# A change to a kernel

A Trainium2 kernel in Tile for eight cores. Each change is traced through the code before it is run; then its result is given, and at the end why.

## The inputs

From the reference program:

~~~python
D_MODEL = 2048
BATCH = 1
SEQ = 256
DEPTH = 1
PLE_DIM = 256
ATTN_HEADS = 8
ATTN_HEAD_DIM = 128
ATTN_BLOCK = 128
MLSTM_HEADS = 4
MLSTM_QK_DIM = 128
MLSTM_V_DIM = 256
MLSTM_CHUNK = 64
CONV_WIDTH = 4
ATTN_WIDTH = ATTN_HEADS * ATTN_HEAD_DIM
MLSTM_QK_WIDTH = MLSTM_HEADS * MLSTM_QK_DIM
MLSTM_WIDTH = MLSTM_HEADS * MLSTM_V_DIM
MIX_WIDTH = ATTN_WIDTH + MLSTM_WIDTH
D_FF = -(-8 * D_MODEL // (3 * 256)) * 256
IN_WIDTHS = (ATTN_WIDTH, ATTN_WIDTH, ATTN_WIDTH, ATTN_HEADS,
             MLSTM_QK_WIDTH, MLSTM_QK_WIDTH, MLSTM_WIDTH, MLSTM_HEADS, MLSTM_HEADS, MLSTM_WIDTH)
IN_COLS = sum(IN_WIDTHS)
EPS = 1e-6
kernel_name = 'fox_mlstm_parallel_hybrid_block'
_first_inputs = setup_float32
_narrow_inputs = setup_float32
~~~

The reference program's inputs, by name, type and shape, before any split over the cores:

~~~text
x: bfloat16 [1, 256, 2048]
p: bfloat16 [1, 1, 256, 256]
w_norm_mix: bfloat16 [1, 2048]
w_in: bfloat16 [1, 2048, 6160]
fox_f_bias: bfloat16 [1, 8]
q_norm_w: bfloat16 [1, 128]
k_norm_w: bfloat16 [1, 128]
mlstm_conv_w: bfloat16 [1, 4, 1024]
mlstm_conv_b: bfloat16 [1, 1024]
mlstm_i_bias: bfloat16 [1, 4]
mlstm_f_bias: bfloat16 [1, 4]
mlstm_out_norm_w: bfloat16 [1, 1024]
w_out: bfloat16 [1, 2048, 2048]
w_norm_ffn: bfloat16 [1, 2048]
w_ffn_gate: bfloat16 [1, 2048, 5632]
w_ffn_up: bfloat16 [1, 2048, 5632]
w_ffn_down: bfloat16 [1, 5632, 2048]
w_norm_ple: bfloat16 [1, 2048]
w_ple_gate: bfloat16 [1, 2048, 2048]
w_ple_proj: bfloat16 [1, 256, 2048]
w_ple_post_norm: bfloat16 [1, 2048]
~~~

## The kernel

This version passes the check below.

~~~python
import concourse.bass as bass
from concourse import mybir
from concourse.replica_groups import get_cc_xor_peer_info, get_hbm_peer
BF = mybir.dt.bfloat16
F32 = mybir.dt.float32
ALU = mybir.AluOpType
ACTF = mybir.ActivationFunctionType
AX = mybir.AxisListType
GROUPS = [list(range(8))]
EPS = 1e-6
QS = 128 ** -0.5
BIG = 1e30
D = 2048
NFF = 704
def input_shard_spec():
    c = ("core_a", "core_b", "hbm")
    q = ("hbm", "core_a", "core_b")
    pair = ("core_a", "core_b")
    return {
        "x": (None, None, "hbm"),
        "w_norm_mix": (None, "hbm"),
        "w_in": (None, "hbm", None),
        "fox_f_bias": (None, c),
        "mlstm_i_bias": (None, pair),
        "mlstm_f_bias": (None, pair),
        "mlstm_out_norm_w": (None, c),
        "w_out": (None, None, q),
        "w_norm_ffn": (None, q),
        "w_ffn_gate": (None, None, c),
        "w_ffn_up": (None, None, c),
        "w_ffn_down": (None, c, None),
        "w_norm_ple": (None, q),
        "w_ple_gate": (None, None, q),
        "w_ple_proj": (None, None, q),
        "w_ple_post_norm": (None, q),
    }
class InOrder:
    def __init__(self, tc, eng):
        self.tc, self.eng, self.last, self.on = tc, eng, None, True
    def __getattr__(self, name):
        fn = getattr(self.eng, name)
        def call(*a, **k):
            one = fn(*a, **k)
            ins = getattr(one, "ins", None)
            if ins is not None:
                if self.on and self.last is not None:
                    self.tc.add_manual_dep(ins, self.last, mybir.DependencyInfo(mybir.DependencyClass.NoSync,
                                                                                mybir.DependencyReason.DATA))
                self.last = ins.name
            return one
        return call
def kernel(tc, ins, outs):
    nc = tc.nc
    out = outs[0][0]
    V, A, PE, GP, SP = nc.vector, nc.scalar, nc.tensor, nc.gpsimd, nc.sync
    with tc.sbuf_pool(name="sb", bufs=1) as sb, tc.sbuf_pool(name="wk", bufs=2) as wk, tc.sbuf_pool(name="ov", bufs=1) as ov, \
            tc.psum_pool(name="ps", bufs=5) as ps, tc.psum_pool(name="pq", bufs=1) as pq, tc.psum_pool(name="pt", bufs=2) as pt:
        def T(name, shape, dt=F32):
            return sb.tile(shape, dt, name=name)
        def O(name, kb, shape, dt=F32):
            return ov.tile(shape, dt, name=name, offset=int(kb * 1024))
        def P(name, shape=(128, 512), dt=F32):
            return ps.tile(list(shape), dt, name=name, tag="acc")
        def PQ(name, shape=(128, 512), dt=F32):
            return pq.tile(list(shape), dt, name=name, tag="own")
        def PT(name, shape, dt=BF):
            return pt.tile(list(shape), dt, name=name, tag="tp")
        mm = PE.matmul
        tsl = [slice(0, 128), slice(128, 256)]
        rvg = T("rvg", [128, 8])
        rvq = [T(f"rvq{t}", [128, 2, 1, 128]) for t in range(2)]
        rvc = T("rvc", [128, 6, 128])
        rvm = [T("rvm0", [128, 2, 128])[:], rvc[:, 0:2, :]]
        rvv = [T("rvv0", [128, 3, 128])[:], rvc[:, 3:6, :]]
        rvo = [T("rvo0", [128, 1, 128])[:], rvc[:, 2:3, :]]
        m1 = [T(f"m1{h}", [128, 256], BF) for h in range(2)]
        e1 = [T(f"e1{h}", [128, 8, 256], BF) for h in range(2)]
        m2 = [T(f"m2{h}", [128, 258 + 4 * h], BF) for h in range(2)]
        e2 = [T(f"e2{h}", [128, 8, 258 + 4 * h], BF) for h in range(2)]
        m3 = [T(f"m3{h}", [128, 8, 256], BF) for h in range(2)]
        e3 = [e1[h][:, :, 0:256] for h in range(2)]
        m4 = [T(f"m4{h}", [128, 258 + 2 * h], BF) for h in range(2)]
        m5 = [T(f"m5{h}", [128, 256], BF) for h in range(2)]
        shared = [rvg[:]] + [r[:] for r in rvq + e1 + e2] + [rvm[0], rvv[0], rvo[0], rvc[:]]
        with tc.collective(replica_groups=GROUPS, shared_outs=shared, sems=24) as cc:
            body(tc, ins, out, T, O, P, PQ, PT, wk, cc, rvg, rvq, rvc, rvm, rvv, rvo, m1, e1, m2, e2, m3, e3, m4, m5)
def body(tc, ins, out, T, O, P, PQ, PT, wk, cc, rvg, rvq, rvc, rvm, rvv, rvo, m1, e1, m2, e2, m3, e3, m4, m5):
    nc = tc.nc
    GP, SP = nc.gpsimd, nc.sync
    V, A, PE = (InOrder(tc, e) for e in (nc.vector, nc.scalar, nc.tensor))
    mm = PE.matmul
    tsl = [slice(0, 128), slice(128, 256)]
    def swap(i, dst, src, ns=1500):
        for arm in tc.SwitchCoreId([mybir.EngineType.Pool]):
            pr = get_hbm_peer(arm.pa)
            cc.remote_dma(dst, src, remote_sem=cc.sems[i], pid=pr.peer_pid, routing_id=pr.peer_routing_id,
                          dma_engine_mask=pr.peer_dma_mask)
        cc.wait_inc(cc.sems[i], 16, acquire=[dst], expected_ns=ns)
    hist = []
    NOSYNC = mybir.DependencyInfo(mybir.DependencyClass.NoSync, mybir.DependencyReason.DATA)
    SYNC = mybir.DependencyInfo(mybir.DependencyClass.Sync, mybir.DependencyReason.DATA)
    def bulk(dst, src, after=None, depth=4):
        one = SP.dma_start(out=dst, in_=src)
        if hist:
            tc.add_manual_dep(one.ins, hist[-1], NOSYNC)
        if len(hist) >= depth:
            tc.add_manual_dep(one.ins, hist[-depth], SYNC)
        if after is not None:
            tc.add_manual_dep(one.ins, after, SYNC)
        hist.append(one.ins.name)
    warm = T("warm", [128, 128], BF)
    with tc.high_priority():
        V.memset(warm[:], 0.0)
    wu = P("wu")
    def warmup(n):
        for _ in range(n):
            mm(wu[:, 0:128], warm[:], warm[:], start=True, stop=True)
    xsrc = ins["x"][0].rearrange("(t p) d -> p t d", p=128)
    x = O("x", 24, [128, 2, 1024], BF)
    prm = T("prm", [8, 128], BF)
    bias = T("bias", [128, 3], BF)
    prm2 = T("prm2", [12, 128], BF)
    SP.dma_start(out=x[:, 0, :], in_=xsrc[:, 0, :])
    nc.scalar.dma_start(out=prm[:], in_=ins["w_norm_mix"][0].rearrange("(k p) -> k p", p=128))
    nc.scalar.dma_start(out=x[:, 1, :], in_=xsrc[:, 1, :])
    pid = SP.partition_id()
    j2 = pid // 2
    pidA = nc.scalar.partition_id()
    bA, oA = (pidA + 1) % 2, pidA % 2
    gcols = (pidA // 2) * 2 + bA, pidA // 2 + 12, pidA // 2 + 8, pidA
    pidV = nc.vector.partition_id()
    bV = (pidV + 1) % 2
    nc.scalar.preload_act_table_set("natural_log_exp_and_others")
    wsrc = ins["w_in"][0].rearrange("(k p) c -> p k c", p=128)
    wb = {}
    woff = {"aq": 0, "ak": 4, "mq": 8, "mk": 10, "mv": 12, "av": 16, "mo": 20}
    wg = T("wg", [128, 8, 16], BF)
    def load_in(nm, off, n, parts, **how):
        wb[nm] = O("w_" + nm, woff[nm], [128, 8, n], BF)
        m = 8 // parts
        for i in range(parts):
            bulk(wb[nm][:, i * m:(i + 1) * m, :], wsrc[:, i * m:(i + 1) * m, bass.ds(off, n)], **how)
    load_in("aq", j2 * 256, 256, 2)
    for i, goff in enumerate((3072, 5128)):
        SP.dma_start(out=wg[:, :, 8 * i:8 * i + 8], in_=wsrc[:, :, goff:goff + 8])
    load_in("ak", j2 * 256 + 1024, 256, 2)
    load_in("mq", j2 * 128 + 3080, 128, 2)
    load_in("mk", j2 * 128 + 3592, 128, 2)
    load_in("mv", j2 * 256 + 4104, 256, 2)
    load_in("av", j2 * 256 + 2048, 256, 2, depth=3)
    pin = T("pin", [128, 2, 256], BF)
    wpp = T("wpp", [128, 2, 256], BF)
    wo = T("wo", [128, 16, 256], BF)
    wosrc = ins["w_out"][0].rearrange("(k p) c -> p k c", p=128)
    rows = T("rows", [128, 3, 256], BF)
    gsrc = ins["w_ffn_gate"][0].rearrange("(k p) c -> p k c", p=128)
    usrc = ins["w_ffn_up"][0].rearrange("(k p) c -> p k c", p=128)
    wgu = []
    for c0, n in ((0, 384), (384, 320)):
        wgu.append(T(f"wgu{len(wgu)}", [128, 16, 2, n], BF))
    def load_gu(i, k):
        c0, n = ((0, 384), (384, 320))[i]
        dep = 4 if i == 0 else 3 if k < 4 else 6
        ks = slice(k, k + 2) if i else slice(k % 8 * 2 + k // 8, k % 8 * 2 + k // 8 + 3, 2)
        bulk(wgu[i][:, ks, 0, :], gsrc[:, ks, c0:c0 + n], depth=dep)
        bulk(wgu[i][:, ks, 1, :], usrc[:, ks, c0:c0 + n], depth=dep)
    def load_row(i, nm):
        bulk(rows[:, i, :], ins[nm][0:1, :].partition_broadcast(128), depth=4 if i == 0 else 7)
    ident = T("ident", [128, 128])
    with tc.high_priority():
        GP.memset(ident[:], 1.0)
        GP.affine_select(ident[:], ident[:], pattern=[[-1, 128]], compare_op=ALU.is_equal, fill=0.0, base=0,
                         channel_multiplier=1)
    identb = T("identb", [128, 128], BF)
    V.tensor_copy(identb[:], ident[:])
    ones = T("ones", [128, 128])
    V.memset(ones[:], 1.0)
    onesb = T("onesb", [128, 128], BF)
    V.memset(onesb[:], 1.0 / 128)
    onecb = T("onecb", [128, 1], BF)
    V.memset(onecb[:], 1.0)
    zrow = T("zrow", [128, 128])
    V.memset(zrow[:], 0.0)
    epsc = T("epsc", [128, 1])
    V.memset(epsc[:], EPS)
    nhalf = T("nhalf", [128, 8])
    V.memset(nhalf[:], -0.5)
    peer = T("peer", [128, 1])
    V.tensor_copy(peer[:], zrow[:, bass.ds(bV, 1)])
    pidG = GP.partition_id()
    hdG = (pidG // 2) * 128
    for s_ in range(2):
        GP.dma_start(out=prm2[2 + 4 * s_:6 + 4 * s_, :], in_=ins["mlstm_conv_w"][0][:, bass.ds(hdG + 512 * s_, 128)])
        GP.dma_start(out=prm2[10 + s_:11 + s_, :], in_=ins["mlstm_conv_b"][0:1, bass.ds(hdG + 512 * s_, 128)])
    GP.dma_start(out=prm2[0:1, :], in_=ins["q_norm_w"][0:1, :])
    GP.dma_start(out=prm2[1:2, :], in_=ins["k_norm_w"][0:1, :])
    maskp = T("maskp", [128, 128])
    GP.memset(maskp[:], 0.0)
    GP.affine_select(maskp[:], maskp[:], pattern=[[1, 128]], compare_op=ALU.is_ge, fill=BIG, base=0,
                     channel_multiplier=-1)
    maskb = T("maskb", [128, 128], BF)
    GP.memset(maskb[:], 0.0)
    GP.affine_select(maskb[:], maskb[:], pattern=[[-1, 128]], compare_op=ALU.is_ge, fill=-BIG, base=0,
                     channel_multiplier=1)
    up = T("up", [128, 2, 259], BF)
    GP.memset(up[:], 0.0)
    GP.dma_start(out=bias[:, 0:1], in_=ins["fox_f_bias"][0:1, 0:1].partition_broadcast(128))
    GP.dma_start(out=bias[:, 1:2], in_=ins["mlstm_f_bias"][0:1, 0:1].partition_broadcast(128))
    GP.dma_start(out=bias[:, 2:3], in_=ins["mlstm_i_bias"][0:1, 0:1].partition_broadcast(128))
    uext = T("uext", [128, 256], BF)
    nuext = T("nuext", [128, 256], BF)
    GP.memset(uext[:], 1.0)
    GP.affine_select(uext[:, 0:128], uext[:, 0:128], pattern=[[1, 128]], compare_op=ALU.is_ge, fill=0.0, base=0,
                     channel_multiplier=-1)
    onw = T("onw", [128, 128], BF)
    GP.dma_start(out=onw[:], in_=ins["mlstm_out_norm_w"][0:1, :].partition_broadcast(128))
    warmup(24)
    prp = PT("prp", [128, 33])
    PE.transpose(prp[:, 0:8], prm[0:8, :], identb[0:8, 0:8])
    wcol = T("wcol", [128, 8])
    V.tensor_copy(wcol[:], prp[:, 0:8])
    sg = T("sg", [128, 2, 4])
    ssx = sg[:, :, 3:4]
    for t in range(2):
        A.activation(m3[t][:, 0:4, :].rearrange("p a b -> p (a b)"), x[:, t, :], ACTF.Square, accum_out=sg[:, t, 3:4])
    xhi = O("xhi", 28, [128, 8, 256], BF)
    xlo = O("xlo", 32, [128, 8, 256], BF)
    xt = []
    for t in range(2):
        tp = PT("xt", [128, 8, 128])
        for k in range(8):
            PE.transpose(tp[:, k, :], x[:, t, k * 128:(k + 1) * 128], identb[:])
        if t == 0:
            warmup(4)
            for i in range(2):
                c = slice(4 * i, 4 * i + 4)
                V.tensor_tensor(xhi[:, c, tsl[0]], tp[:, c, :], wcol[:, c].rearrange("p (k o) -> p k o", o=1).to_broadcast([128, 4, 128]), ALU.mult)
        else:
            for k in range(8):
                A.activation(xhi[:, k, tsl[1]], tp[:, k, :], ACTF.Copy, scale=wcol[:, k:k + 1])
        for k in range(8):
            V.scalar_tensor_tensor(xlo[:, k, tsl[t]], tp[:, k, :], wcol[:, k:k + 1], xhi[:, k, tsl[t]], ALU.mult, ALU.subtract)
    xs = T("xs", [128, 2, 256], BF)
    wgs = T("wgs", [128, 8, 4], BF)
    for i, c_ in enumerate(gcols):
        A.copy(wgs[:, :, i:i + 1], wg[:, :, bass.ds(c_, 1)])
    A.copy(xs[:], x[:, :, bass.ds(pidA // 2 * 256, 256)])
    V.tensor_scalar(nuext[:], uext[:], -1.0, None, op0=ALU.mult)
    go = T("go", [128, 2, 1])
    def proj_gates():
        gp = P("gp")
        for xx in (xhi, xlo):
            if xx is xlo:
                yield
            for t in range(2):
                for k in range(8):
                    mm(gp[:, 4 * t:4 * t + 4], xx[:, k, tsl[t]], wgs[:, k, :], start=(t == 0 and xx is xhi and k == 0),
                       stop=(t == 1 and xx is xlo and k == 7))
        gpv = gp[:, 0:8].rearrange("p (t c) -> p t c", t=2)
        V.tensor_copy(sg[:, :, 0:3], gpv[:, :, 0:3])
        swap(0, rvg[:], sg[:].rearrange("p t c -> p (t c)"))
        V.tensor_copy(go[:], gpv[:, :, 3:4])
    scol = T("scol", [128, 2, 2])
    emsx, rstd = scol[:, 0, :], scol[:, 1, :]
    cb = [T(f"cb{t}", [128, 8, 128]) for t in range(2)]
    psq = {}
    psm, psp, psv, pso = ([c[:, a:b, :] for c in cb] for a, b in ((0, 2), (2, 3), (3, 7), (7, 8)))
    def proj_qk(t, i):
        nm = ("aq", "ak")[i]
        if i == 0:
            psq[t] = (P, PQ)[t]("p_qk", [128, 2, 2, 128])
        p_ = psq[t]
        for xx in (xhi, xlo):
            for h in range(2):
                for k in range(8):
                    mm(p_[:, i, h, :], wb[nm][:, k, h * 128:(h + 1) * 128], xx[:, k, tsl[t]],
                       start=(i == 0 and h == 0 and xx is xhi and k == 0), stop=(i == 1 and h == 1 and xx is xlo and k == 7))
                if i == 1 and h == 1 and xx is xlo:
                    s_ = wk.tile([128, 2, 1, 128], F32, name="sq_")
                    if t == 0:
                        A.copy(s_[:], p_[:, :, bass.ds(bA, 1), :])
                    else:
                        V.tensor_copy(s_[:], p_[:, :, bass.ds(bV, 1), :])
                    swap(1 + 4 * t, rvq[t][:], s_[:])
                    o_ = psq[t] = wk.tile([128, 2, 1, 128], F32, name="oq_")
                    A.copy(o_[:], p_[:, :, bass.ds(oA, 1), :])
                yield
    def proj_mqk(t):
        p_ = P("p_mqk", [128, 2, 128])
        for i, nm in enumerate(("mq", "mk")):
            for k in range(8):
                mm(p_[:, i, :], wb[nm][:, k, :], xhi[:, k, tsl[t]], start=(k == 0), stop=(k == 7))
            if i == 1:
                s_ = psm[t]
                A.copy(s_, p_[:])
                if t == 0:
                    swap(2, rvm[0], s_)
            yield
    def proj_v(t):
        p_ = P("p_v", [128, 2, 2, 128])
        for i, nm in enumerate(("mv", "av")):
            for k in range(8):
                mm(p_[:, i, :, :].rearrange("p h c -> p (h c)"), xhi[:, k, tsl[t]], wb[nm][:, k, :], start=(k == 0), stop=(k == 7))
                if k == 3:
                    yield
            if i == 1:
                b_ = psv[t].rearrange("p (a b o) c -> p a b o c", a=2, o=1)
                for n_, at in ((0, bA), (1, oA)):
                    A.activation(b_[:, n_], p_[:, :, bass.ds(at, 1), :], ACTF.Copy, scale=rstd[:, t:t + 1])
                if t == 0:
                    swap(3, rvv[0], psv[0][:, 0:3, :])
            yield
    def proj_o(t):
        p_ = P("p_o", [128, 2, 128])
        for k in range(8):
            mm(p_[:].rearrange("p h c -> p (h c)"), xhi[:, k, tsl[t]], wb["mo"][:, k, :], start=(k == 0), stop=(k == 7))
            if k == 3:
                yield
        A.copy(psp[t], p_[:, bass.ds(bA, 1), :])
        if t == 0:
            swap(4, rvo[0], psp[0])
        A.copy(pso[t], p_[:, bass.ds(oA, 1), :])
        yield
    pc = T("pc", [128, 12])
    wqs = T("wqs", [128, 1])
    hcb = T("hcb", [128, 2])
    dg = T("dg", [128, 8, 128], BF)
    def params():
        prp2 = PT("prp2", [128, 33])
        PE.transpose(prp2[:, 0:12], prm2[:], identb[0:12, 0:12])
        A.copy(pc[:], prp2[:, 0:12])
        V.tensor_scalar(wqs[:], pc[:, 0:1], QS, None, op0=ALU.mult)
        V.tensor_scalar(hcb[:], pc[:, 10:12], -1.0, None, op0=ALU.mult)
        for j in range(8):
            if j < 3:
                A.activation(dg[:, j, :], identb[:], ACTF.Copy, scale=pc[:, 2 + j:3 + j])
            else:
                V.tensor_scalar(dg[:, j, :], identb[:], pc[:, 2 + j:3 + j], None, op0=ALU.mult)
    msx = T("msx", [128, 2])
    nrstd = T("nrstd", [128, 2])
    gt = T("gt", [128, 2, 3])
    sh, sl_ = T("sh", [128, 2, 2], BF), T("sl_", [128, 2, 2], BF)
    gh, gl = T("gh", [128, 2, 3], BF), T("gl", [128, 2, 3], BF)
    def split(hi, lo, src):
        V.tensor_copy(hi, src)
        V.tensor_tensor(lo, src, hi, ALU.subtract)
    tmp = {}
    def gates():
        rv = rvg[:].rearrange("p (t c) -> p t c", t=2)
        V.tensor_tensor(msx[:].rearrange("p (t c) -> p t c", c=1), ssx, rv[:, :, 3:4], ALU.add)
        V.tensor_scalar(msx[:], msx[:], 1.0 / D, EPS, op0=ALU.mult, op1=ALU.add)
        lnx = T("lnx", [128, 2])
        A.activation(lnx[:], msx[:], ACTF.Ln)
        A.activation(rstd, lnx[:], ACTF.Exp, scale=-0.5)
        gs_ = tmp["gsum"] = T("gsum", [128, 2, 3])
        V.tensor_tensor(gs_[:, :, 0:1], go[:], rv[:, :, 0:1], ALU.add)
        V.tensor_tensor(gs_[:, :, 1:3], sg[:, :, 1:3], rv[:, :, 1:3], ALU.add)
        V.tensor_scalar(emsx, msx[:], EPS, None, op0=ALU.mult)
    def gates2():
        gs_ = tmp["gsum"]
        split(sh[:], sl_[:], scol[:])
        for t in range(2):
            V.scalar_tensor_tensor(gt[:, t, :], gs_[:, t, :], rstd[:, t:t + 1], bias[:], ALU.mult, ALU.add)
        V.tensor_scalar(nrstd[:], rstd, -1.0, None, op0=ALU.mult)
        gab = T("gab", [128, 2, 2])
        A.activation(gab[:], gt[:, :, 0:2], ACTF.Abs)
        gex = T("gex", [128, 2, 2])
        A.activation(gex[:], gab[:], ACTF.Exp, scale=-1.0)
        gln = T("gln", [128, 2, 2])
        A.activation(gln[:], gex[:], ACTF.Ln, bias=1.0)
        V.scalar_tensor_tensor(gt[:, :, 0:2], gt[:, :, 0:2], 0.0, gln[:], ALU.min, ALU.subtract)
        split(gh[:], gl[:], gt[:])
    def spread(dst, his, los, j, rhs, start, stop):
        for one in (his, los):
            mm(dst, bc(one[:, j[0], j[1]:j[1] + 1]), rhs, start=(start and one is his), stop=(stop and one is los))
    def bc(ap):
        return ap.to_broadcast([128, 128])
    rrow = T("rrow", [128, 128])
    acol = T("acol", [128, 2])
    mrow = T("mrow", [128, 256])
    enm = T("enm", [128, 256])
    enc = T("enc", [128, 2])
    wt = [T("wt0", [128, 1, 128]), T("wt1", [128, 2, 128])]
    def rowscale():
        rrp = tmp["rrp"] = P("rrp")
        for t in range(2):
            spread(rrp[:, tsl[t]], sh, sl_, (1, t), identb[:], True, True)
    ftot = T("ftot", [128, 3])
    def mgates(t):
        ap_ = P("arp")
        a, fr = ap_[:, 0:128], ap_[:, 128:256]
        spread(a, gh, gl, (t, 1), nuext[:, 0:128], True, False)
        spread(a, gh, gl, (t, 2), identb[:], False, True)
        spread(fr, gh, gl, (t, 1), uext[:, 0:128], True, True)
        for one in (gh, gl):
            mm(ap_[:, 256:257], uext[:, 0:128], one[:, t, 1:2], start=(one is gh), stop=(one is gl))
        V.tensor_tensor(acol[:, t:t + 1], gt[:, t, 2:3], ap_[:, 256:257], ALU.subtract)
        tmp["ar", t] = ap_
        mr = mrow[:, tsl[t]]
        if t == 0:
            V.tensor_tensor_scan(mr, a, zrow[:], 0.0, ALU.max, ALU.max)
        else:
            V.tensor_tensor_scan(mr, a, ftot[:, 0:1].to_broadcast([128, 128]), ftot[:, 1:2], ALU.max, ALU.max)
        V.tensor_tensor(wt[t][:, t, :], mr, maskp[:], ALU.add)
        V.tensor_tensor(enm[0:1, tsl[t]], fr[0:1, :], mr[0:1, :], ALU.add)
    def mtotal():
        V.tensor_copy(ftot[:, 0:1], tmp["ar", 0][:, 255:256])
        V.tensor_tensor(ftot[:, 1:2], ftot[:, 0:1], mrow[:, 127:128], ALU.add)
        V.tensor_tensor(ftot[:, 2:3], ftot[:, 0:1], acol[:, 0:1], ALU.add)
    def mgates2(t):
        mr = mrow[:, tsl[t]]
        ap_ = tmp["ar", t]
        A.activation(wt[t][:, t, :], wt[t][:, t, :], ACTF.Exp, scale=-1.0, bias=acol[:, t:t + 1])
        A.activation(enm[0:1, tsl[t]], enm[0:1, tsl[t]], ACTF.Exp, scale=-1.0)
        if t == 1:
            A.activation(wt[1][:, 0, :], mr, ACTF.Exp, scale=-1.0, bias=ftot[:, 2:3])
    def menm(t):
        ap_ = tmp["ar", t]
        mm(ap_[:, 260:261], enm[0:1, tsl[t]], ones[0:1, 0:1], start=True, stop=True)
        V.tensor_copy(enc[:, t:t + 1], ap_[:, 260:261])
    def f32(m, c):
        return m[..., c:c + 2].bitcast(F32)
    qk = T("qk", [128, 2, 256])
    def qkn1(t):
        qr = tmp["qr", t] = wk.tile([128, 2, 128], F32, name="qr")
        V.tensor_tensor(qr[:].rearrange("p i (o c) -> p i o c", o=1), psq[t][:], rvq[t][:], ALU.add)
        tmp["gate"] = V.last
        sq = wk.tile([128, 2, 128], BF, name="sq")
        A.activation(sq[:], qr[:], ACTF.Square)
        tmp["sq", t] = sq
    def qkn1b(t):
        sq = tmp["sq", t]
        qp = tmp["qp", t] = P("qp", [128, 2, 128])
        for i in range(2):
            spread(qp[:, i, :], sh, sl_, (0, t), identb[:], True, False)
            mm(qp[:, i, :], onesb[:], sq[:, i, :], start=False, stop=True)
    def qkn2(t):
        qr, qp = tmp["qr", t], tmp["qp", t]
        rq = wk.tile([128, 2, 128], F32, name="rq")
        A.activation(rq[:], qp[:], ACTF.Ln)
        A.activation(rq[:], rq[:], ACTF.Exp, scale=-0.5)
        yield
        for i in range(2):
            V.scalar_tensor_tensor(qk[:, i, tsl[t]], qr[:, i, :], wqs[:] if i == 0 else pc[:, 1:2], rq[:, i, :],
                                   ALU.mult, ALU.mult)
    vm = T("vm", [128, 2, 257], BF)
    V.memset(vm[:, :, 256:257], 1.0)
    va = T("va", [128, 2, 128], BF)
    def v_sum(t):
        b_ = psv[t]
        V.tensor_tensor(vm[:, t, 0:128], b_[:, 0, :], rvv[t][:, 2, :], ALU.add)
        V.tensor_tensor(vm[:, t, 128:256], b_[:, 2, :], rvv[t][:, 0, :], ALU.add)
        V.tensor_tensor(va[:, t, :], b_[:, 3, :], rvv[t][:, 1, :], ALU.add)
    atn = {}
    def lg1(t):
        n = 128 * (t + 1)
        lp = tmp["lp", t] = P("lp")
        spread(lp[:, 0:n], gh, gl, (0, 0), nuext[:, 0:n], True, False)
        if t == 1:
            spread(lp[:, 128:256], gh, gl, (1, 0), nuext[:, 0:128], False, False)
        mm(lp[:, t * 128:n], identb[:], maskb[:], start=False, stop=False)
        yield
        mm(lp[:, 0:n], qk[:, 0, tsl[t]], qk[:, 1, 0:n], start=False, stop=True)
    def lg2(t):
        n = 128 * (t + 1)
        lp = tmp["lp", t]
        nmx = wk.tile([128, 1], F32, name="nmx")
        V.tensor_reduce(nmx[:], lp[:, 0:n], axis=AX.X, op=ALU.max, negate=True)
        pr = wk.tile([128, 256], F32, name="pr")
        rs = wk.tile([128, 1], F32, name="rs")
        A.activation(pr[:, 0:n], lp[:, 0:n], ACTF.Exp, bias=nmx[:], accum_out=rs[:])
        tmp["pr", t] = pr, rs
    def lg3(t):
        n = 128 * (t + 1)
        pr, rs = tmp["pr", t]
        V.reciprocal(rs[:], rs[:])
        pb = wk.tile([128, 256], BF, name="pb")
        V.tensor_scalar(pb[:, 0:n], pr[:, 0:n], rs[:], None, op0=ALU.mult)
        atn[t] = pb
    def attn_pt(t):
        pb = atn[t]
        ptt = PT("ptt", [128, 2, 128])
        for s in range(t + 1):
            PE.transpose(ptt[:, s, :], pb[:, s * 128:(s + 1) * 128], identb[:])
        pbt = wk.tile([128, 2, 128], BF, name="pbt")
        V.tensor_copy(pbt[:, 0:t + 1, :], ptt[:, 0:t + 1, :])
        atn[t] = pbt
    def attn_pv(t):
        pbt = atn[t]
        op = P("op")
        for s in range(t + 1):
            mm(op[:, 0:128], va[:, s, :], pbt[:, s, :], start=(s == 0), stop=(s == t))
        yield
        A.copy(m1[t][:, 0:128], op[:, 0:128])
    mqk = T("mqk", [128, 2, 256], BF)
    st = [T("st0", [128, 1, 128], BF), T("st1", [128, 2, 128], BF)]
    def cv1(t):
        us = wk.tile([128, 2, 128], F32, name="us")
        V.tensor_tensor(us[:], psm[t], rvm[t], ALU.add)
        V.tensor_tensor(up[:, :, 3 + 128 * t:131 + 128 * t], us[:], (tmp["rrp"][:, 0:128] if t == 0 else rrow[:]).rearrange("p (o c) -> p o c", o=1).to_broadcast([128, 2, 128]), ALU.mult)
        if t == 0:
            V.tensor_copy(rrow[:], tmp["rrp"][:, 128:256])
    def cvz(t):
        zp = tmp["zp", t] = P("zp", [128, 2, 128])
        for i in range(2):
            for j in range(4):
                mm(zp[:, i, :], dg[:, 4 * i + j, :], up[:, i, j + 128 * t:j + 128 * t + 128], start=(j == 0), stop=(j == 3))
    def cv2(t):
        zp = tmp["zp", t]
        th = tmp["th", t] = wk.tile([128, 2, 128], F32, name="th")
        for i in range(2):
            A.activation(th[:, i, :], zp[:, i, :], ACTF.Exp, scale=-1.0, bias=hcb[:, i:i + 1])
        V.tensor_scalar(th[:], th[:], 1e18, None, op0=ALU.min)
        A.activation(th[:], th[:], ACTF.Ln, bias=1.0)
        A.activation(th[:], th[:], ACTF.Exp, scale=-1.0)
    def cv3(t):
        zp, th = tmp["zp", t], tmp["th", t]
        for i in range(2):
            V.scalar_tensor_tensor(mqk[:, i, tsl[t]], zp[:, i, :], pc[:, 10 + i:11 + i], th[:, i, :], ALU.add, ALU.mult)
    def scores(t):
        sp = P("sp", [128, 2, 128])
        for s in range(t + 1):
            mm(sp[:, s, :], mqk[:, 1, tsl[s]], mqk[:, 0, tsl[t]], start=True, stop=True)
        V.scalar_tensor_tensor(st[t][:], sp[:, 0:t + 1, :], QS, wt[t][:], ALU.mult, ALU.mult)
    def nd1(t):
        nd = tmp["nd", t] = P("nd")
        for s in range(t + 1):
            mm(nd[:, 0:257], st[t][:, s, :], vm[:, s, :], start=(s == 0), stop=(s == t))
    def nd2(t):
        nd = tmp["nd", t]
        hd = tmp["hd", t] = wk.tile([128, 8], F32, name="hd")
        hsq = wk.tile([128, 256], F32, name="hsq", tag="junk")
        V.tensor_scalar(hd[:, 0:1], nd[:, 256:257], -1.0, enc[:, t:t + 1], op0=ALU.mult, op1=ALU.max)
        V.tensor_tensor(hd[:, 1:2], nd[:, 256:257], hd[:, 0:1], ALU.max)
        V.scalar_tensor_tensor(hd[:, 2:3], hd[:, 1:2], EPS, hd[:, 1:2], ALU.mult, ALU.mult)
        A.activation(hsq[:], nd[:, 0:256], ACTF.Square, accum_out=hd[:, 3:4])
        A.activation(hd[:, 4:5], hd[:, 3:4], ACTF.Ln, scale=1.0 / 256, bias=hd[:, 2:3])
        A.activation(hd[:, 5:6], hd[:, 4:5], ACTF.Exp, scale=-0.5)
        tmp["exp", t] = A.last
    def nd3(t):
        nd, hd = tmp["nd", t], tmp["hd", t]
        g = tmp["g", t] = wk.tile([128, 128], BF, name="g")
        V.scalar_tensor_tensor(g[:], nd[:, 128:256], hd[:, 5:6], tmp["mog", t][:], ALU.mult, ALU.mult)
    def og1(t):
        mog = tmp["mog", t] = wk.tile([128, 128], F32, name="mog")
        V.tensor_tensor(mog[:].rearrange("p (o c) -> p o c", o=1), pso[t], rvo[t], ALU.add)
    def og2(t):
        mog = tmp["mog", t]
        A.activation(mog[:], mog[:], ACTF.Exp, scale=nrstd[:, t:t + 1])
    def og3(t):
        mog = tmp["mog", t]
        V.tensor_scalar(mog[:], mog[:], 1e18, None, op0=ALU.min)
        A.activation(mog[:], mog[:], ACTF.Ln, bias=1.0)
        A.activation(mog[:], mog[:], ACTF.Exp, scale=-1.0)
    def og4(t):
        mog = tmp["mog", t]
        V.tensor_tensor(mog[:], mog[:], onw[:], ALU.mult)
    def mout(t):
        gT = PT("gT", [128, 128])
        PE.transpose(gT[:], tmp["g", t][:], identb[:])
        V.tensor_copy(m1[t][:, 128:256], gT[:])
    er = T("er", [128, 2, 256])
    def ebranch():
        ptp = PT("ptp", [128, 2, 256])
        for t in range(2):
            for k in range(2):
                PE.transpose(ptp[:, k, tsl[t]], pin[:, t, k * 128:(k + 1) * 128], identb[:])
        pT = T("pT", [128, 2, 256], BF)
        A.copy(pT[:], ptp[:])
        yield
        for t in range(2):
            ep = P("ep")
            for k in range(2):
                mm(ep[:, 0:256], pT[:, k, tsl[t]], wpp[:, k, :], start=(k == 0), stop=(k == 1))
            A.copy(er[:, t, :], ep[:, 0:256])
            junk2 = wk.tile([128, 256], F32, name="junk2", tag="junk")
            A.activation(junk2[:], er[:, t, :], ACTF.Square, accum_out=f32(m2[1], 258 + 2 * t))
    def bcast(i, dst, src):
        raw = mybir.dt.uint16
        cc.remote_dma_broadcast_einops(dst.bitcast(raw), src.bitcast(raw), remote_sem=cc.sems[9 + i], repeat="R p f -> S p R f")
        cc.wait_inc(cc.sems[9 + i], 16, acquire=[dst])
    def a2a(i, dst, src):
        n_ = cc.remote_dma_broadcast_einops(dst, src[:], remote_sem=cc.sems[9 + i], rearrange="R p S f -> S p R f")
        cc.wait_inc(cc.sems[9 + i], n_, acquire=[dst])
    def kslot(e, k):
        kb = k // 2
        return e[:, (kb % 4) * 2 + kb // 4, (k % 2) * 128:(k % 2) * 128 + 128]
    def qblk(r):
        return (r % 2) * 4 + r // 2
    def stat(name, ap, cnt, n_, act_=False, after=None):
        r = T(name, [128, n_])
        V.tensor_scalar(r[:], ap, 1.0 / cnt, EPS, op0=ALU.mult, op1=ALU.add)
        if act_:
            A.activation(r[:], r[:], ACTF.Ln)
            A.activation(r[:], r[:], ACTF.Exp, scale=-0.5)
        else:
            one = GP.tensor_tensor(r[:], r[:], nhalf[:, 0:n_], ALU.pow)
            if after is not None:
                tc.add_manual_dep(one.ins, after.ins.name, NOSYNC)
        return r
    x2 = T("x2", [128, 2, 256])
    x2h = T("x2h", [128, 2, 256], BF)
    x2l = T("x2l", [128, 2, 256], BF)
    rb = T("rb", [128, 2, 128])
    def half_out(h):
        e = e1[h]
        for c in ((slice(0, 128), slice(128, 256)) if h == 0 else (slice(0, 256),)):
            pa = tmp["pa", h, c.start] = PQ("pa") if c.start == 0 else P("pa")
            mm(pa[:, c], identb[:], xs[:, h, c], start=True, stop=False)
            for b in range(2):
                for r in range(8):
                    mm(pa[:, c], e[:, r, tsl[b]], wo[:, 8 * b + r, c], start=False, stop=(b == 1 and r == 7))
                if b == 0:
                    yield
            yield
    def send_x2a():
        xw = tmp["xwa"] = wk.tile([128, 128], BF, name="xwa", bufs=1)
        V.tensor_tensor(xw[:], tmp["pa", 0, 0][:, 0:128], rows[:, 0, 0:128], ALU.mult)
        A.copy(x2[:, 0, 0:128], tmp["pa", 0, 0][:, 0:128])
        yield
        tp = PT("tp2", [128, 256])
        PE.transpose(tp[:, 0:128], xw[:], identb[:])
        V.tensor_copy(m2[0][:, 0:128], tp[:, 0:128])
        bcast(2, e2[0][:, :, 0:128], m2[0][:, 0:128])
    def send_x2b():
        xw = wk.tile([128, 128], BF, name="xwb", bufs=1)
        V.tensor_tensor(xw[:], tmp["pa", 0, 128][:, 128:256], rows[:, 0, 128:256], ALU.mult)
        A.copy(x2[:, 0, 128:256], tmp["pa", 0, 128][:, 128:256])
        junk3 = wk.tile([128, 256], F32, name="junk3", tag="junk")
        A.activation(junk3[:], x2[:, 0, :], ACTF.Square, accum_out=f32(m2[0], 256))
        yield
        tp = PT("tp2", [128, 256])
        PE.transpose(tp[:, 0:128], xw[:], identb[:])
        V.tensor_copy(m2[0][:, 128:256], tp[:, 0:128])
        bcast(13, e2[0][:, :, 128:258], m2[0][:, 128:258])
    def send_x2(h):
        pa = tmp["pa", h, 0]
        tail = send_norm(pa[:, 0:256], rows[:, 0, :], m2[h], True)
        yield
        tail()
        bcast(2 + h, e2[h][:], m2[h][:])
    def keep_x2(h):
        pa = tmp["pa", h, 0]
        A.copy(x2[:, h, :], pa[:, 0:256])
        V.tensor_copy(x2h[:, h, :], x2[:, h, :])
        V.tensor_tensor(x2l[:, h, :], x2[:, h, :], x2h[:, h, :], ALU.subtract)
    def send_norm(src, wrow, m, split=False):
        xw = wk.tile([128, 256], BF, name="xw")
        V.tensor_tensor(xw[:], src, wrow, ALU.mult)
        junk3 = wk.tile([128, 256], F32, name="junk3", tag="junk")
        A.activation(junk3[:], src, ACTF.Square, accum_out=f32(m, 256))
        def tail():
            tp = PT("tp2", [128, 256])
            for i in range(2):
                PE.transpose(tp[:, i * 128:(i + 1) * 128], xw[:, i * 128:(i + 1) * 128], identb[:])
            V.tensor_copy(m[:, 0:256], tp[:])
        if split:
            return tail
        tail()
    def rowstat(name, e, after=None):
        s = wk.tile([128, 1], F32, name="s_" + name)
        V.tensor_reduce(s[:], f32(e, 256), axis=AX.XY, op=ALU.add)
        return stat(name, s[:], D, 1, after=after)
    act = O("act", 24, [128, 2, 6, 128], BF)
    rh, rl = T("rh", [128, 2, 1], BF), T("rl", [128, 2, 1], BF)
    def gu_scale(h):
        r2 = rowstat(f"r2{h}", e2[h])
        split(rh[:, h, :], rl[:, h, :], r2[:])
    def gu_scale2(h):
        rp = P("rp")
        spread(rp[:, 0:128], rh, rl, (h, 0), identb[:], True, True)
        V.tensor_copy(rb[:, h, :], rp[:, 0:128])
    rs3 = T("rs3", [128, 3])
    def stats_b():
        V.tensor_reduce(rs3[:], e2[1][:, :, 256:262].bitcast(F32).rearrange("p r c -> p c r"), axis=AX.X, op=ALU.add)
        V.tensor_scalar(rs3[:, 0:1], rs3[:, 0:1], 1.0 / D, EPS, op0=ALU.mult, op1=ALU.add)
        V.tensor_scalar(rs3[:, 1:3], rs3[:, 1:3], 4.0 / D, 4.0 * EPS, op0=ALU.mult, op1=ALU.add)
        GP.tensor_tensor(rs3[:], rs3[:], nhalf[:, 0:3], ALU.pow)
    def stats_use():
        split(rh[:, 1, :], rl[:, 1, :], rs3[:, 0:1])
    def eweight(t):
        V.scalar_tensor_tensor(er[:, t, :], er[:, t, :], rs3[:, 1 + t:2 + t], rows[:, 2, :], ALU.mult, ALU.mult)
    EO = [*range(0, 16, 2), *range(1, 16, 2)]
    def gu_head(h):
        e = e2[h]
        EV, OD = EO[0:8], EO[8:16]
        units = [(j, i, ks) for j in range(3) for i in range(2) for ks in (EV, OD)]
        if h == 0:
            first = [u for u in units if u[1] == 0 and u[2] is EV]
            units = first + [u for u in units if u not in first]
        for j, i, ks in units:
            if ks is EV and i == 0:
                tmp["gu", j] = P("gu", [128, 2, 128])
            for k in ks:
                mm(tmp["gu", j][:, i, :], wgu[0][:, k, i, j * 128:(j + 1) * 128], kslot(e, k), start=(k == 0), stop=(k == 15))
            yield
    def gu_gs(h, j):
        gs = tmp["gs", j] = wk.tile([128, 2, 128], F32, name="gs", bufs=3)
        V.tensor_tensor(gs[:], tmp["gu", j][:], rb[:, h:h + 1, :].to_broadcast([128, 2, 128]), ALU.mult)
    def gu_silu(j):
        sl = tmp["sl", j] = wk.tile([128, 128], F32, name="sl")
        A.activation(sl[:], tmp["gs", j][:, 0, :], ACTF.Silu)
    def gu_act(h, j):
        V.tensor_tensor(act[:, h, j, :], tmp["sl", j][:], tmp["gs", j][:, 1, :], ALU.mult)
    def gu_last(h):
        e = e2[h]
        w = wgu[1][:].rearrange("p k i c -> p k (i c)")
        gs = wk.tile([128, 5, 128], F32, name="gs5", bufs=1)
        sl = wk.tile([128, 3, 128], F32, name="sl3", bufs=1)
        LO, HI = range(8), range(8, 16)
        units = [(i, ks) for i in range(5) for ks in (LO, HI)]
        units.insert(1, units.pop(4))
        gus = {}
        for n, (i, ks) in enumerate(units):
            i0, i1 = (0, 2) if i < 2 else (2, 5)
            if i0 not in gus:
                gus[i0] = P("gu", [128, i1 - i0, 128])
            gu = gus[i0]
            for k in ks:
                mm(gu[:, i - i0, :], w[:, k, i * 128:(i + 1) * 128], kslot(e, k), start=(k == 0), stop=(k == 15))
            yield
            if n != 4 and n != 9:
                continue
            V.tensor_tensor(gs[:, i0:i1, :], gu[:], rb[:, h:h + 1, :].to_broadcast([128, i1 - i0, 128]), ALU.mult)
            if i0 == 0:
                A.activation(sl[:, 0:2, :], gs[:, 0:2, :], ACTF.Silu)
            else:
                A.activation(sl[0:64, 2, :], gs[0:64, 2, :], ACTF.Silu)
        lo, hi = slice(0, 64), slice(64, 128)
        for n, (gp_, gi, up_, ui) in enumerate(((lo, 0, hi, 2), (hi, 0, lo, 3), (lo, 1, hi, 3), (hi, 1, lo, 4), (lo, 2, hi, 4))):
            V.tensor_tensor(act[gp_, h, 3 + n // 2, :], sl[gp_, gi, :], gs[up_, ui, :], ALU.mult)
    def gu_whole(h):
        yield from gu_head(h)
        yield from gu_last(h)
    def down(h, c):
        dp = P("dp")
        for j in range(6):
            kk = 128 if j < 5 else 64
            mm(dp[:], act[0:kk, h, j, :], wd[0:kk, j, c * 512:(c + 1) * 512], start=(j == 0), stop=(j == 5))
        b = c // 2
        j0 = 2 * (c % 2)
        dst = m3[h][:].rearrange("p (j b) f -> p b j f", b=2)[:, b, j0:j0 + 2, :]
        src = dp[:].rearrange("p (j f) -> p j f", j=2)
        if c % 2 == 0:
            A.copy(dst, src)
        else:
            V.tensor_copy(dst, src)
    def down_piece(p):
        blocks = ((0, 0, 4), (1, 0, 3), (1, 3, 4))
        dps = [P("dp") for _ in blocks]
        def part(i, js):
            b, s0, s1 = blocks[i]
            n = (s1 - s0) * 128
            for j in js:
                kk = 128 if j < 5 else 64
                src = wd[0:kk, j, b * 1024:(b + 1) * 1024].rearrange("q (s f) -> q s f", f=256)[:, s0:s1, p * 128:(p + 1) * 128]
                mm(dps[i][:, 0:n].rearrange("q (s f) -> q s f", f=128), act[0:kk, 1, j, :], src, start=(j == 0), stop=(j == 5))
        if p == 0:
            for i in range(3):
                part(i, range(3))
        for i, (b, s0, s1) in enumerate(blocks):
            part(i, range(3, 6) if p == 0 else range(6))
            n = (s1 - s0) * 128
            dp = dps[i]
            dst = m3[1][:].rearrange("p (j b) f -> p b j f", b=2)[:, b, s0:s1, p * 128:(p + 1) * 128]
            src = dp[:, 0:n].rearrange("q (s f) -> q s f", f=128)
            if i == 1:
                A.copy(dst, src)
            else:
                V.tensor_copy(dst, src)
        a2a((5, 10)[p], e3[1][:, :, p * 128:(p + 1) * 128], m3[1][:, :, p * 128:(p + 1) * 128])
    x3 = T("x3", [128, 2, 256])
    ss3 = T("ss3", [128, 2])
    def x3_piece(p):
        c = slice(p * 128, (p + 1) * 128)
        o = p * 130
        xp = P("xp")
        mm(xp[:, 0:128], identb[:], x2h[:, 1, c], start=True, stop=False)
        mm(xp[:, 0:128], identb[:], x2l[:, 1, c], start=False, stop=False)
        for r in range(8):
            mm(xp[:, 0:128], identb[:], e3[1][:, r, c], start=False, stop=(r == 7))
        xw = wk.tile([128, 128], BF, name="xw3")
        V.tensor_tensor(xw[:], xp[:, 0:128], rows[:, 1, c], ALU.mult)
        junk = wk.tile([128, 128], F32, name="junk4", tag="junk")
        A.activation(junk[:], xp[:, 0:128], ACTF.Square, accum_out=f32(m4[1], o + 128))
        yield
        tp = PT("tp3", [128, 128])
        PE.transpose(tp[:], xw[:], identb[:])
        V.tensor_copy(m4[1][:, o:o + 128], tp[:])
        bcast((7, 11)[p], e2[1][:, :, o:o + 130], m4[1][:, o:o + 130])
        A.copy(x3[:, 1, c], xp[:, 0:128])
    ple = {}
    def ple_piece(p):
        e = e2[1]
        o = p * 130
        if p == 0:
            ple[0], ple[1] = PQ("zp3"), P("zp3")
            V.tensor_reduce(ss3[:, 0:1], f32(e, 128), axis=AX.XY, op=ALU.add)
            V.tensor_scalar(ss3[:, 0:1], ss3[:, 0:1], 4.0 / D, 4.0 * EPS, op0=ALU.mult, op1=ALU.add)
        for c in range(2):
            for kb in range(8):
                r = (kb % 4) * 2 + kb // 4
                mm(ple[c][:, 0:128], e[:, r, o:o + 128], wpg[:, 2 * kb + p, c * 128:(c + 1) * 128],
                   start=(p == 0 and kb == 0), stop=(p == 1 and kb == 7))
    def ple_end():
        r3 = T("r31", [128, 1])
        V.tensor_reduce(ss3[:, 1:2], f32(e2[1], 258), axis=AX.XY, op=ALU.add)
        V.tensor_scalar(r3[:], ss3[:, 1:2], 4.0 / D, ss3[:, 0:1], op0=ALU.mult, op1=ALU.add)
        GP.tensor_tensor(r3[:], r3[:], nhalf[:, 0:1], ALU.pow)
        tg = wk.tile([128, 256], F32, name="tg")
        for p in range(2):
            c = slice(p * 128, (p + 1) * 128)
            A.activation(tg[:, c], ple[p][:, 0:128], ACTF.Tanh, scale=r3[:])
            V.tensor_tensor(tg[:, c], tg[:, c], er[:, 1, c], ALU.mult)
        for p in range(2):
            c = slice(p * 128, (p + 1) * 128)
            V.tensor_tensor(e1[1][:, 0, c], tg[:, c], x3[:, 1, c], ALU.add)
        send_out(1)
    def half_x3(h):
        V.tensor_reduce(x3[:, h, :], e3[h].rearrange("p r c -> p c r"), axis=AX.X, op=ALU.add)
        V.tensor_tensor(x3[:, h, :], x3[:, h, :], x2[:, h, :], ALU.add)
        tail = send_norm(x3[:, h, :], rows[:, 1, :], m4[h], True)
        yield
        tail()
        bcast(6 + h, e2[h][:, :, 0:258], m4[h][:])
    def half_ple(h):
        e = e2[h]
        zp = tmp["zp2"] = P("zp2")
        for k in range(16):
            mm(zp[:, 0:256], kslot(e, k), wpg[:, k, :], start=(k == 0), stop=(k == 15))
            yield
    def ple_scale(h):
        r3 = tmp["r3", h] = rowstat(f"r3{h}", e2[h])
        V.tensor_scalar(r3[:], r3[:], 0.5, None, op0=ALU.mult)
    def ple_tanh(h):
        tg = tmp["tg", h] = wk.tile([128, 256], F32, name="tg")
        A.activation(tg[:], tmp["zp2"][:, 0:256], ACTF.Tanh, scale=tmp["r3", h][:])
    def ple_out(h):
        tg = tmp["tg", h]
        V.scalar_tensor_tensor(tg[:], tg[:], 1.0, er[:, h, :], ALU.add, ALU.mult)
        V.tensor_tensor(e1[h][:, 0, :], tg[:], x3[:, h, :], ALU.add)
    def send_out(h):
        sem = cc.sems[17 + h]
        for arm in tc.SwitchCoreId([mybir.EngineType.Pool]):
            r = arm.logical % 8
            peers = [get_cc_xor_peer_info(arm.logical - r + i, i, node_id_4=arm.node_id_4) for i in range(8)]
            if r:
                cc.remote_dma(e1[h][:, r, :], e1[h][:, 0, :], remote_sem=sem, pid=peers[r].peer_pid,
                              routing_id=peers[r].peer_routing_id, dma_engine_mask=peers[r].peer_dma_mask)
            else:
                n = sum(bin(p.peer_dma_mask).count("1") for p in peers[1:])
                cc.wait_inc(sem, n, acquire=[e1[h][:, 1:8, :]], expected_ns=1500)
        for b in range(2):
            eng = SP if b == 0 or h == 0 else nc.scalar
            eng.dma_start(out=out[h * 128:(h + 1) * 128, b * 1024:(b + 1) * 1024].rearrange("p (j f) -> p j f", j=4),
                          in_=e1[h][:].rearrange("p (j b) f -> p b j f", b=2)[:, b, :, 0:256])
    def run(g):
        for _ in g:
            pass
    def second():
        for g in (proj_qk(1, 0), proj_qk(1, 1), proj_mqk(1), proj_v(1), proj_o(1)):
            yield from g
    rest = second()
    def fill(n):
        for _ in range(n):
            next(rest, None)
    V.on = A.on = False
    def step(g, n):
        for _ in range(n):
            next(g, None)
    gq, gg = proj_qk(0, 0), proj_gates()
    run(gq)
    step(gg, 1)
    gk = proj_qk(0, 1)
    step(gk, 2)
    V.on = A.on = True
    run(gg)
    params()
    run(gk)
    gates()
    run(proj_mqk(0))
    gates2()
    load_in("mo", j2 * 256 + 5136, 256, 2, depth=3)
    for i in range(4):
        bulk(wo[:, 4 * i:4 * i + 4, :], wosrc[:, 4 * i:4 * i + 4, :], depth=3)
    load_row(0, "w_norm_ffn")
    for k in range(0, 16, 2):
        load_gu(0, k)
    for k in range(0, 16, 2):
        load_gu(1, k)
    bulk(pin[:], ins["p"][0, 0].rearrange("(t p) d -> p t d", p=128), depth=7)
    bulk(wpp[:], ins["w_ple_proj"][0].rearrange("(k p) c -> p k c", p=128), depth=7)
    load_row(1, "w_norm_ple")
    load_row(2, "w_ple_post_norm")
    gv = proj_v(0)
    step(gv, 2)
    qkn1(0)
    fill(1)
    rowscale()
    cv1(0)
    run(gv)
    qkn1b(0)
    fill(1)
    cvz(0)
    run(qkn2(0))
    cv2(0)
    v_sum(0)
    mgates(0)
    go_ = proj_o(0)
    step(go_, 1)
    mgates2(0)
    cv3(0)
    run(go_)
    run(lg1(0))
    lg2(0)
    fill(2)
    scores(0)
    menm(0)
    og1(0)
    og2(0)
    og3(0)
    lg3(0)
    fill(1)
    nd1(0)
    nd2(0)
    fill(2)
    attn_pt(0)
    og4(0)
    fill(1)
    nd3(0)
    run(attn_pv(0))
    fill(3)
    mout(0)
    bcast(0, e1[0][:, :, 0:128], m1[0][:, 0:128])
    bcast(12, e1[0][:, :, 128:256], m1[0][:, 128:256])
    mtotal()
    mgates(1)
    qkn1(1)
    mgates2(1)
    fill(4)
    qkn1b(1)
    qn = qkn2(1)
    next(qn)
    ho = half_out(0)
    step(ho, 2)
    sx, sy = send_x2a(), send_x2b()
    next(sx)
    run(qn)
    step(ho, 1)
    run(sx)
    step(ho, 1)
    next(sy)
    menm(1)
    lg = lg1(1)
    next(lg)
    run(sy)
    run(lg)
    fill(9)
    swap(6, rvc[:], cb[1][:, 0:6, :])
    lg2(1)
    lg3(1)
    gA = gu_whole(0)
    step(gA, 3)
    attn_pt(1)
    gu_scale(0)
    step(gA, 2)
    cv1(1)
    v_sum(1)
    step(gA, 4)
    gu_scale2(0)
    cvz(1)
    gu_gs(0, 0)
    cv2(1)
    av = attn_pv(1)
    next(av)
    gu_gs(0, 1)
    step(gA, 4)
    cv3(1)
    og1(1)
    og2(1)
    scores(1)
    og3(1)
    run(av)
    bcast(1, e1[1][:, :, 0:128], m1[1][:, 0:128])
    gu_gs(0, 2)
    step(gA, 1)
    nd1(1)
    nd2(1)
    og4(1)
    one = A.preload_act_table_set("silu_and_others")
    tc.add_manual_dep(one.ins, tmp["exp", 1], NOSYNC)
    step(gA, 3)
    nd3(1)
    step(gA, 1)
    mout(1)
    for j in range(3):
        gu_silu(j)
        gu_act(0, j)
    V.on = A.on = False
    bcast(14, e1[1][:, :, 128:256], m1[1][:, 128:256])
    wd = O("wd", 0, [128, 6, D], BF)
    dsrc = ins["w_ffn_down"][0]
    for c in range(2):
        for i in range(6):
            kk = 128 if i < 5 else 64
            bulk(wd[0:kk, i, c * 1024:(c + 1) * 1024], dsrc[i * 128:i * 128 + kk, c * 1024:(c + 1) * 1024], depth=6)
    wpg = O("wpg", 28, [128, 16, 256], BF)
    pgsrc = ins["w_ple_gate"][0].rearrange("(k p) c -> p k c", p=128)
    for i in range(4):
        bulk(wpg[:, 4 * i:4 * i + 4, :], pgsrc[:, 4 * i:4 * i + 4, :], depth=1)
    eb = ebranch()
    next(eb)
    step(gA, 3)
    run(eb)
    run(gA)
    run(half_out(1))
    sx = send_x2(1)
    next(sx)
    down(0, 0)
    run(sx)
    keep_x2(1)
    V.on = True
    down(0, 1)
    down(0, 2)
    stats_b()
    down(0, 3)
    a2a(4, e3[0], m3[0])
    stats_use()
    gB = gu_whole(1)
    step(gB, 2)
    gu_scale2(1)
    eweight(0)
    eweight(1)
    step(gB, 2)
    gu_gs(1, 0)
    gu_silu(0)
    step(gB, 4)
    gu_act(1, 0)
    gu_gs(1, 1)
    gu_silu(1)
    gx = half_x3(0)
    next(gx)
    gu_act(1, 1)
    step(gB, 4)
    gu_gs(1, 2)
    gu_silu(2)
    step(gB, 3)
    gu_act(1, 2)
    run(gx)
    run(gB)
    ple_scale(0)
    zp2 = half_ple(0)
    down_piece(0)
    V.on = A.on = True
    down_piece(1)
    g0, g1 = x3_piece(0), x3_piece(1)
    next(g0)
    step(zp2, 4)
    run(g0)
    step(zp2, 4)
    next(g1)
    step(zp2, 4)
    run(g1)
    V.tensor_tensor(x3[:, 1, :], x3[:, 1, :], er[:, 1, :], ALU.add)
    run(zp2)
    ple_tanh(0)
    ple_out(0)
    send_out(0)
    ple_piece(0)
    wu = P("wu")
    for i in range(12):
        mm(wu[:, 0:128], identb[:], identb[:], start=True, stop=True)
    ple_piece(1)
    ple_end()
~~~

## The check

Each version is built for the chip and then run in the instruction-level simulator with its race detector on. The run must end, and the outputs must be finite and agree with the reference within bounds. A version can fail by a data race, a semaphore race, a deadlock, NaN or inf, wrong values, a read of memory that it has not written, or a refusal by the build. The simulator fills memory that was never written with NaN and refuses most reads of bytes that still belong to an earlier tile. Tile gives a tile its slot at its first write; tiles of one tag take their slots in the order in which the code first writes them, while other ready work may be reordered; a deadlock over slots is found when the kernel is built.

## Change 1, to the kernel above

~~~diff
--- before.py
+++ after.py
@@ -69,10 +69,11 @@
         tsl = [slice(0, 128), slice(128, 256)]
         rvg = T("rvg", [128, 8])
         rvq = [T(f"rvq{t}", [128, 2, 1, 128]) for t in range(2)]
-        rvc = T("rvc", [128, 6, 128])
-        rvm = [T("rvm0", [128, 2, 128])[:], rvc[:, 0:2, :]]
-        rvv = [T("rvv0", [128, 3, 128])[:], rvc[:, 3:6, :]]
-        rvo = [T("rvo0", [128, 1, 128])[:], rvc[:, 2:3, :]]
+        rvc = T("rvc", [128, 1024], BF)
+        rvx = rvc[:, 512:1024].rearrange("p (a c) -> p a c", c=128)
+        rvm = [T("rvm0", [128, 2, 128])[:], rvc[:, 0:512].bitcast(F32).rearrange("p (a c) -> p a c", c=128)]
+        rvv = [T("rvv0", [128, 3, 128], BF)[:], rvx[:, 1:4, :]]
+        rvo = [T("rvo0", [128, 1, 128], BF)[:], rvx[:, 0:1, :]]
         m1 = [T(f"m1{h}", [128, 256], BF) for h in range(2)]
         e1 = [T(f"e1{h}", [128, 8, 256], BF) for h in range(2)]
         m2 = [T(f"m2{h}", [128, 258 + 4 * h], BF) for h in range(2)]
@@ -262,9 +263,11 @@
         V.tensor_copy(go[:], gpv[:, :, 3:4])
     scol = T("scol", [128, 2, 2])
     emsx, rstd = scol[:, 0, :], scol[:, 1, :]
-    cb = [T(f"cb{t}", [128, 8, 128]) for t in range(2)]
+    cb = [T(f"cb{t}", [128, 1280], BF) for t in range(2)]
     psq = {}
-    psm, psp, psv, pso = ([c[:, a:b, :] for c in cb] for a, b in ((0, 2), (2, 3), (3, 7), (7, 8)))
+    psm = [c[:, 0:512].bitcast(F32).rearrange("p (a c) -> p a c", c=128) for c in cb]
+    cbx = [c[:, 512:1280].rearrange("p (a c) -> p a c", c=128) for c in cb]
+    psp, psv, pso = ([c[:, a:b, :] for c in cbx] for a, b in ((0, 1), (1, 5), (5, 6)))
     def proj_qk(t, i):
         nm = ("aq", "ak")[i]
         if i == 0:
@@ -956,7 +959,7 @@
     run(sy)
     run(lg)
     fill(9)
-    swap(6, rvc[:], cb[1][:, 0:6, :])
+    swap(6, rvc[:].bitcast(mybir.dt.uint16), cb[1][:, 0:1024].bitcast(mybir.dt.uint16))
     lg2(1)
     lg3(1)
     gA = gu_whole(0)
~~~

### Trace

1. The diff, hunk by hunk.
 - Hunk 1, `kernel`: `rvc` goes from f32 `[128, 6, 128]` to bf16 `[128, 1024]`. A view `rvx` covers columns 512 to 1023 as `[128, 4, 128]`. `rvm[1]` becomes a bitcast f32 view of columns 0 to 511. `rvv[0]` and `rvo[0]` become bf16 tiles; `rvv[1]` and `rvo[1]` become slices of `rvx`.
 - Hunk 2, `body`: `cb[t]` goes from f32 `[128, 8, 128]` to bf16 `[128, 1280]`. `psm` is an f32 bitcast of columns 0 to 511; `psp`, `psv`, `pso` are bf16 slices of `cbx`.
 - Hunk 3: `swap(6, ...)` now sends `cb[1][:, 0:1024]` to `rvc`, both bitcast to uint16. No PSUM tag, semaphore index or count is altered.

2. Layout arithmetic for the receive side. `rvc` is 1024 × 2 = 2048 bytes per partition. Columns 0:512 are 1024 bytes, which is 256 f32, and `"p (a c) -> p a c", c=128` gives `[128, 2, 128]`, the shape `rvm[0]` has. Columns 512:1024 are 512 bf16 = 4 × 128, so `rvx` has slots 0 to 3. `rvo[1]` is slot 0 (columns 512 to 639), and `rvv[1]` is slots 1 to 3 (columns 640 to 1023). The three views are disjoint and fill the tile.

3. Layout arithmetic for the send side. `cb[t]` has 1280 columns; 512:1280 is 768 = 6 × 128. `psp` is slot 0 (columns 512 to 639), `psv` slots 1 to 4 (640 to 1151), `pso` slot 5 (1152 to 1279). The send takes 0:1024, hence `psm`, `psp` and `psv` slots 0, 1, 2. Laid on `rvc`, `psm` lands on `rvm[1]`, `psp` on `rvo[1]`, and `psv[:, 0:3]` on `rvv[1]`. The old send, `cb[1][:, 0:6, :]`, carried the same pieces in the same order. The offsets agree at every border: 512, 640 and 1024.

4. Do the t = 0 exchanges still match in type and shape? `swap(2, rvm[0], s_)`: f32 `[128, 2, 128]` on both sides, with `s_` the bitcast view of `cb[0]`. `swap(3, rvv[0], psv[0][:, 0:3, :])`: bf16 `[128, 3, 128]` on both sides. `swap(4, rvo[0], psp[0])`: bf16 `[128, 1, 128]` on both sides. No cast is asked of any DMA, which matters because the Trainium skill's page on DMA allows a cast only on the software path. `swap(6)` is uint16 `[128, 1024]` on both sides. Types closed.

5. Are all 1024 columns of `cb[1]` written before the send? They come from `second()`. Its yields are: `proj_qk(1, 0)` 4, `proj_qk(1, 1)` 4, `proj_mqk(1)` 2, `proj_v(1)` 4, `proj_o(1)` 2, so 16. The fills before the swap are 1, 1, 2, 1, 2, 1, 3 and 4, that is 15, then `fill(9)`. The generator is exhausted before `swap(6, ...)`. Within it `A.copy(s_, p_[:])` writes `psm[1]`. The two `A.activation(b_[:, n_], ...)` calls write `psv` slots 0, 1 and then 2, 3, since `"p (a b o) c -> p a b o c"` with a=2, o=1 makes b=2. `A.copy(psp[t], ...)` writes slot 0 of `cbx`. `pso[1]` is written after `psp[1]` and is outside the sent range. No byte of the send is unwritten.

6. Could the dependency from the f32 write of `psm[1]` to the uint16 read in the swap be lost through the two bitcasts? Both views derive from the one tile `cb[1]`. The kernel already depends on this form: `accum_out=f32(m2[0], 256)` writes through an f32 bitcast of a bf16 tile, and `bcast(13, ...)` sends `src.bitcast(raw)` with raw uint16. That shows the construct builds and that overlap is resolved over a bitcast. On the receive side `acquire=[dst]` names a view covering all 2048 bytes of `rvc`, so reads through `rvm[1]`, `rvv[1]` and `rvo[1]` all overlap the acquired range. The overlap closes it.

7. Is there a remote-write race on `rvc`? It has no earlier local access: its only readers are `cv1(1)`, `v_sum(1)` and `og1(1)`, called after `swap(6, ...)`, and each reads a part of the acquired range. The peer writes it once, on `cc.sems[6]`, awaited once for 16. The other swaps use indices 0, 1, 2, 3, 4 and 5, and the broadcasts start at 9. `rvc[:]` is still listed in `shared`, as are `rvm[0]`, `rvv[0]` and `rvo[0]`. No semaphore is reused.

8. Operand legality of the writers. `A.copy(psp[t], p_[:, bass.ds(bA, 1), :])` and the scaled Copy read fp32 PSUM and write bf16 SBUF; the PSUM page's 4-byte rule binds writes into PSUM only. `A.copy(s_, p_[:])` writes f32 from byte 0 of a tile, so the 4-byte alignment that an f32 access needs holds as long as the tile itself starts on 4 bytes; SBUF tiles are padded to larger units. `cbx` starts at byte 1024.

9. Operand legality of the readers. `v_sum`: `b_[:, 0, :]` and `rvv[t][:, 2, :]` are bf16 `[128, 128]`, with output `vm` in bf16. The indices 0, 2, 3 into four slots and 2, 0, 1 into three slots stay in bounds. `og1`: `pso[t]` and `rvo[t]` are `[128, 1, 128]` bf16, with the output `mog` an f32 view of that shape. `cv1`: two f32 views `[128, 2, 128]`. All inputs start at partition 0, so the quadrant hazard on the VectorE page does not arise. VectorE computes in fp32 and converts each stream element. These are elementwise adds, not accumulations; `vm` and `va` were already bf16 results.

10. Stale names: do any lines still index the old three-dimensional `cb` or `rvc`? The printed uses of `cb` are its definition, the slices and the swap; of `rvc`, its definition, the views, `shared`, the parameter lists and the swap. `psm`, `psp`, `psv` and `pso` are used only in the ways above. None remains.

11. Space and PSUM. Every altered tile shrinks (`cb` 4096 to 2560 bytes, `rvc` 3072 to 2048, `rvv0` 1536 to 768, `rvo0` 512 to 256), and PSUM is untouched. No sum is needed.

12. Precision. Each half-sum of v and of the output gate is now rounded to bf16 before the add, on both the sent and the kept side, a relative error of at most 2^-9 per half. The v path already uses only `xhi`, a bf16 rounding of the input, with bf16 weights, and the sum is rounded to bf16 in `vm` and `va`. Two further independent roundings are of the same size as the existing ones and are averaged by the attention and score weights. The gate goes through `og2` as an exponent argument, where an error of a few thousandths of its value moves the sigmoid very little. The path sensitive to the stabilised q/k and the convolution stays f32: `psm` and `rvq` keep their width. Large cancellation between the two halves is possible only for elements whose sum is small, and the absolute error there stays small. The bounds are not printed, so a small doubt stays.

13. Bit patterns in transit: the f32 part of `cb[1]` viewed as bf16 could look like NaN, but the swap sends uint16 and `rvm[1]` reads f32, so no bf16 reading of those bytes occurs.

14. Weighing: no ordering, type, shape or initialisation fault was found. The riskiest new access is the packed `swap(6, ...)`, closed by the matching borders 512, 640 and 1024 and by `acquire=[dst]` over the whole tile. The one remaining risk is tolerance, from the extra bf16 rounding of v and the gate. The forecast is that the version passes.

Verdict before the run: it passes the check (chance of passing: 88 in 100).

### Result

The version passed the check.

## Why change 1 passed

A near version produced NaN or inf:

~~~text
concourse.bass_interp.WorkerFailure: Worker process crashed during simulation: 1 (exit code 1), 2 (exit code 1), 3 (exit code 1), 4 (exit code 1), 5 (exit code 1), 6 (exit code 1), 7 (exit code 1), 8 (exit code 1)
Worker 1 raised bass_rust.NonfiniteError: cb1_320 has 133 nan elements, 0.101470947265625%
(The other workers' errors are in this exception's `raised`, and on stderr.)
~~~

From that version to this one:

~~~diff
--- before.py
+++ after.py
@@ -960,5 +960,5 @@
     run(lg)
     fill(9)
-    swap(6, rvc[:], cb[1][:, 0:1024])
+    swap(6, rvc[:].bitcast(mybir.dt.uint16), cb[1][:, 0:1024].bitcast(mybir.dt.uint16))
     lg2(1)
     lg3(1)
~~~

The riskiest place is the packed send. `cb[1][:, 0:1024]` mixes two kinds of data: columns 0:512 hold `psm[1]`, 256 f32 values per partition, and columns 512:1024 hold bf16 values. The tile's declared dtype is BF, so an unbitcast send presents every f32 as two bf16 numbers. The low half of an f32 is mantissa bits, and those can form the bf16 exponent of all ones.

The near version sent `cb[1][:, 0:1024]` plainly and stopped with `cb1_320 has 133 nan elements, 0.101470947265625%`. That percentage gives 131072 elements, which is 128 × 1024, exactly the sent view. The low halves number 128 × 256 = 32768. If their bits are roughly random, about 1 in 256 is non-finite, nearly all of them NaN: some 127, close to 133. The data itself was sound: the version that passed sends the same bytes and differs only in the two bitcasts, so the finite check had misread them.

The line that keeps it right is `swap(6, rvc[:].bitcast(mybir.dt.uint16), cb[1][:, 0:1024].bitcast(mybir.dt.uint16))`. An integer view has no NaN, the bytes travel unchanged, and `rvm[1]` bitcasts columns 0:512 back to F32. The borders 512, 640 and 1024 agree on both sides, and `acquire=[dst]` covers all of `rvc`. The rule comes from the message and the code. Whether a chip would mind the plain bf16 send was not run.

The trace in hindsight. The forecast was right. Step 13 decided it: it names the bf16 reading of f32 bytes and closes it with the uint16 view, which is what separates the near version. Steps 2, 3 and 5 recount correctly: the borders match, there are 16 yields, and 15 are consumed before `fill(9)`.

Step 12 has one false number: "a relative error of at most 2^-9 per half". bf16 keeps 8 significant bits, so round-to-nearest errs by up to about 2^-8. Its conclusion survives, and the pass settles its doubt about tolerance for these inputs. Step 6 rests partly on the tracking of bitcasts in constructs that the earlier kernel already used; the pass agrees with it in the simulator.

To carry over. When f32 and bf16 fields are packed into one bf16 tile and moved in one transfer, check that the transfer uses an integer view, since this simulator rejects f32 low halves that read as bf16 NaN, and that the field borders agree on both sides.
